# A change to a kernel

A Trainium2 kernel in raw Bass. Each change is traced through the code before it is run; then its result is given, and at the end why.

## The inputs

From the reference program:

~~~python
D_MODEL = 1024
BATCH = 1
SEQ = 1024
DEPTH = 2
GRID_W = 64
ATTN_Q_HEADS = 8
ATTN_KV_HEADS = 2
ATTN_HEAD_DIM = 64
ATTN_WIDTH = ATTN_Q_HEADS * ATTN_HEAD_DIM
ATTN_KV_WIDTH = ATTN_KV_HEADS * ATTN_HEAD_DIM
Q_BLOCK = 128
RET_HEADS = 4
RET_HEAD_DIM = 128
RET_WIDTH = RET_HEADS * RET_HEAD_DIM
RET_CHUNK = 128
N_BRANCHES = 2
ROPE_THETA = 10000.0
EPS = 1e-6
IN_SPLITS = (ATTN_WIDTH, ATTN_KV_WIDTH, ATTN_KV_WIDTH, ATTN_WIDTH,
             RET_WIDTH, RET_WIDTH, RET_WIDTH, RET_WIDTH, N_BRANCHES * D_MODEL)
D_IN = sum(IN_SPLITS)
kernel_name = "hybrid_gqa_retention_gated_encoder"
_drawn_inputs = setup_inputs
def setup_inputs(seed: int = 0) -> dict:
    key = jax.random.key(seed)
    ks = jax.random.split(key, 14)
    f32 = jnp.float32
    x = jax.random.normal(ks[0], (BATCH, SEQ, D_MODEL), f32)
    norm_g = 1.0 + 0.02 * jax.random.normal(ks[1], (DEPTH, D_MODEL), f32)
    w_in = jax.random.normal(ks[2], (DEPTH, D_MODEL, D_IN), f32) * D_MODEL ** -0.5
    attn_q_norm = 1.0 + 0.02 * jax.random.normal(ks[3], (DEPTH, ATTN_HEAD_DIM), f32)
    attn_k_norm = 1.0 + 0.02 * jax.random.normal(ks[4], (DEPTH, ATTN_HEAD_DIM), f32)
    base_logit = jnp.log(2.0 ** (5.0 + jnp.arange(RET_HEADS, dtype=f32)) - 1.0)
    ret_decay_fwd = base_logit[None] + 0.1 * jax.random.normal(ks[5], (DEPTH, RET_HEADS), f32)
    ret_decay_bwd = base_logit[None] + 0.1 * jax.random.normal(ks[6], (DEPTH, RET_HEADS), f32)
    ret_gn_w = 1.0 + 0.02 * jax.random.normal(ks[7], (DEPTH, RET_WIDTH), f32)
    w_branch_attn = jax.random.normal(ks[8], (DEPTH, ATTN_WIDTH, D_MODEL), f32) * ATTN_WIDTH ** -0.5
    w_branch_ret = jax.random.normal(ks[9], (DEPTH, RET_WIDTH, D_MODEL), f32) * RET_WIDTH ** -0.5
    w_out = jax.random.normal(ks[10], (DEPTH, D_MODEL, D_MODEL), f32) * D_MODEL ** -0.5
    final_norm_g = 1.0 + 0.02 * jax.random.normal(ks[11], (D_MODEL,), f32)
    return {"x": x, "norm_g": norm_g, "w_in": w_in, "attn_q_norm": attn_q_norm,
            "attn_k_norm": attn_k_norm, "ret_decay_fwd": ret_decay_fwd,
            "ret_decay_bwd": ret_decay_bwd, "ret_gn_w": ret_gn_w,
            "w_branch_attn": w_branch_attn, "w_branch_ret": w_branch_ret,
            "w_out": w_out, "final_norm_g": final_norm_g}
def setup_inputs(seed=0):
    import zlib
    import numpy as np
    out = dict(_drawn_inputs(seed))
    spreads = {}
    factors = {'norm_g': 2.789,
     'attn_q_norm': 8.0,
     'attn_k_norm': 8.0,
     'ret_gn_w': 6.353,
     'final_norm_g': 2.831}
    for name, (base, spread) in spreads.items():
        noise = np.random.default_rng([zlib.crc32(name.encode()), seed]).standard_normal(out[name].shape)
        drawn = base * np.exp(spread * noise) if base else spread * noise
        out[name] = __import__('jax').numpy.asarray(drawn.astype(out[name].dtype))
    for name, factor in factors.items():
        out[name] = (out[name] * factor).astype(out[name].dtype)
    return out
~~~

## The kernel

This version passes the check below. Parts that the changes do not touch are left out, as marked.

~~~python
from contextlib import ExitStack
import numpy as np
import concourse.bass as bass
from concourse import mybir
F32 = mybir.dt.float32
F32R = mybir.dt.float32r
I32 = mybir.dt.int32
ALU = mybir.AluOpType
ACT = mybir.ActivationFunctionType
AXX = mybir.AxisListType.X
P = 128
DM = 1024
# ... lines 13 to 16 left out
GRP = QH // KVH
# ... lines 18 to 22 left out
K = DM // P
# ... lines 24 to 26 left out
D_IN = C_GM + 2 * DM
# ... lines 28 to 37 left out
MAGIC = 1597463007.0
# ... lines 39 to 47 left out
N_S = 4
E_OPS = 20
E_DONE = {3: 6, 1: 12, 2: 16, 4: 20}
N_P = 7
# ... lines 52 to 55 left out
K_R = 4
R_ORDER = (1, 5, 0, 2, 3, 4, 6)
N_R = K_R * N_P
# ... lines 59 to 75 left out
IN_W = (0, 1, 3, 5)
def build(nc, x, gains, w_in, qn, kn, decays, gn_w, w_a, w_r, w_o,
          ident, rope_a, rope_r, dist, idx, xs, ys, wos, out):
    with ExitStack() as ctx:
        def sem(name):
            return ctx.enter_context(nc.semaphore(name))
        def sb(c, name, shape, dt=F32):
            return c.enter_context(nc.sbuf_tensor(name, [P] + shape, dt))
        ps = ctx.enter_context(nc.psum_tensor("ps", [P, 8, 512], F32))
        with ExitStack() as ph:
            hsum = sb(ph, "hsum", [K, SEQ])
        hT_hi = sb(ctx, "hT_hi", [K, SEQ], F32R)
        with ExitStack() as ph:
# ... lines 89 to 91 left out
        with ExitStack() as pw_:
# ... lines 93 to 107 left out
        nt = sb(ctx, "nt", [T * (GRP + 1) + T])
# ... lines 109 to 115 left out
        with ExitStack() as pu:
            ua_hi = sb(pu, "ua_hi", [KA, SEQ], F32R)
            ua_lo = sb(pu, "ua_lo", [KA, SEQ], F32R)
        xh = sb(ctx, "xh", [T, DM])
        with ExitStack() as p1:
# ... lines 121 to 127 left out
        with ExitStack() as p2:
            pT_hi = sb(p2, "pT_hi", [2, T, 256], F32R)
            pT_lo = sb(p2, "pT_lo", [2, T, 256], F32R)
        with ExitStack() as pz:
# ... lines 132 to 134 left out
        with ExitStack() as pr:
            w1x = sb(pr, "w1x", [8, 512])
        ur_lo = sb(ctx, "ur_lo", [KA, SEQ], F32R)
        with ExitStack() as p0:
            raw3 = sb(p0, "raw3", [K, P])
        with ExitStack() as pc:
            us = sb(pc, "us", [T, 2, RD])
            oc = sb(pc, "oc", [T, RD])
            g2 = sb(pc, "g2", [T, RD])
            ctR = sb(pc, "ctR", [2, T, RD])
            ra = sb(pc, "ra", [T, 2 * RD])
            rb = sb(pc, "rb", [2, 2 * RD])
            qkT = sb(pc, "qkT", [T, 2 * P])
            pm = sb(pc, "pm", [2, P])
            vv = sb(pc, "vv", [2, RD])
            vd = sb(pc, "vd", [2, 2 * RD])
            y_st = sb(pc, "y_st", [2, 512])
        with ExitStack() as pq:
            sqj = sb(pq, "sqj", [512])
        with ExitStack() as pk:
            sb(pk, "below_junk2", [2 * SEQ])
            junk2 = sb(pk, "junk2", [DM])
        with ExitStack() as pb:
            gT = sb(pb, "gT", [2, SEQ])
            q_st = sb(pb, "q_st", [GRP, SEQ], F32R)
            k_st = sb(pb, "k_st", [2, SEQ], F32R)
        xm = sb(ctx, "xm", [T, DM])
        with ExitStack() as p3:
            thA = sb(p3, "thA", [2, 512])
        with ExitStack() as pp_:
            pp = sb(pp_, "pp", [3, SEQ])
        hb = sb(ctx, "hb", [2, DM])
        with ExitStack() as pg:
            w12 = sb(pg, "w12", [4, 512])
        gB = sb(ctx, "gB", [DM])
        with ExitStack() as pv:
            v_st = sb(pv, "v_st", [T, 2 * HD], F32R)
            av = sb(pv, "av", [2, 256])
        with ExitStack() as pj:
            junk = sb(pj, "junk", [DM])
        consts_in, x_saved = map(sem, ("consts_in", "x_saved"))
        x_in = [sem("x_in%d" % i) for i in range(6)]
        idf_in, raw3_in, a_zero = map(sem, ("idf_in", "raw3_in", "a_zero"))
        x_back = [[sem("x_back%d%d" % (r, c)) for c in range(2)] for r in range(2)]
        out_done = [sem("out_done0"), sem("out_done1")]
        raw_in = [sem("raw_in0"), sem("raw_in1")]
        w_rounded, w_half, w_ready, phase_end = map(sem, ("w_rounded", "w_half", "w_ready", "phase_end"))
        pro_dve, pro_act, newton = map(sem, ("pro_dve", "pro_act", "newton"))
        gain_in, a_sq, h_ready, h_tr, h_hi, h_lo = map(sem, ("gain_in", "a_sq", "h_ready", "h_tr", "h_hi", "h_lo"))
        b_tab, b_gain, b_proj, b_z, b_sq, b_vh, b_ssum, b_free = map(sem, (
            "b_tab", "b_gain", "b_proj", "b_z", "b_sq", "b_vh", "b_ssum", "b_free"))
        b_gate, b_tanh, b_gated, b_norm, b_cos, b_sin, b_rot, b_hi, b_lo, b_tr, b_qT, b_kT = map(sem, (
            "b_gate", "b_tanh", "b_gated", "b_norm", "b_cos", "b_sin", "b_rot", "b_hi", "b_lo", "b_tr", "b_qT", "b_kT"))
        s_done, s_max, s_exp, s_rcp, p_norm, p_tr, p_hi, p_lo = map(sem, (
            "s_done", "s_max", "s_exp", "s_rcp", "p_norm", "p_tr", "p_hi", "p_lo"))
        pv_done, av_lo, av_sum, av_gated, ua_h, ua_l = map(sem, ("pv_done", "av_lo", "av_sum", "av_gated", "ua_h", "ua_l"))
        c_tab, c_dec, c_arg, c_mexp, c_gw, c_zero = map(sem, ("c_tab", "c_dec", "c_arg", "c_mexp", "c_gw", "c_zero"))
        c_qkp, c_rot, c_o, c_tr, c_T = map(sem, ("c_qkp", "c_rot", "c_o", "c_tr", "c_T"))
        c_vgp, c_v, c_th, c_g, c_qk, c_pm, c_u, c_uf, c_ub, c_pv, c_oc = map(sem, (
            "c_vgp", "c_v", "c_th", "c_g", "c_qk", "c_pm", "c_u", "c_uf", "c_ub", "c_pv", "c_oc"))
        c_back, c_x, c_xa, c_xb, c_bn, c_mv, c_y, c_yg, c_ytr, c_uh, c_ul = map(sem, (
            "c_back", "c_x", "c_xa", "c_xb", "c_bn", "c_mv", "c_y", "c_yg", "c_ytr", "c_uh", "c_ul"))
        d_ya, y_ev, d_yb, r_ev, d_mA, d_mB, d_mg = map(sem, ("d_ya", "y_ev", "d_yb", "r_ev", "d_mA", "d_mB", "d_mg"))
        y_out = [sem("y_out0"), sem("y_out1")]
        y_in = [sem("y_in0"), sem("y_in1")]
        e_op, e_hi, e_lo = map(sem, ("e_op", "e_hi", "e_lo"))
# ... lines 201 to 205 left out
        r_out = [sem("r_out0"), sem("r_out1")]
# ... lines 207 to 223 left out
        uq = [t_[:].rearrange("p a (b c) -> p (a b) c", c=512) for t_ in (ua_hi, ua_lo, ur_hi)]
        def h_quarter(t_, r, c, h=None):
            a = slice(4 * c, 4 * c + 4) if h is None else slice(4 * c + 2 * h, 4 * c + 2 * h + 2)
            return t_[:, a, r * 512:(r + 1) * 512]
# ... lines 228 to 242 left out
            return uq[n][:, k], uq[n][:, 4 + k]
        def g_slot(t_, x):
            e = x % 8
            return t_[:, 4 * (e % 2):4 * (e % 2) + 4, e // 2 * P:(e // 2 + 1) * P]
        def g_raw(b):
            return raw[:, b % 2, 4 * (b // 2):4 * (b // 2) + 4]
        G_SRC = (0, None, 2, 1, 0, 2, 3)
        def g_src(x):
            b = G_SRC[x % N_Q]
            return g_slot(wsum, x) if b is None else g_raw(b)
        def gate_at(m, at):
            return w1x[:, 4 * (m % 2) + 2 * at[1] + at[0]]
        def lo_done(mm, q):
            if q in LO_DVE:
                return g_wd, len(LO_DVE) * mm + LO_DVE.index(q) + 1
            return g_wp, len(LO_POOL) * mm + LO_POOL.index(q) + 1
        def g_given(x):
            return x // N_Q * N_GIVE + GIVEN[x % N_Q]
        def left(r, kh, h):
            a = 4 * kh + 2 * h
            return xm[:, a:a + 2, r * 512:(r + 1) * 512]
        def left_slot(p, h):
            a, n = 4 * (A_SLOT[p] // 2) + 2 * h, A_SLOT[p] % 2
            return hT_hi[:, a:a + 2, n * 512:(n + 1) * 512], hT_lo[:, a:a + 2, n * 512:(n + 1) * 512]
        def left_total(p, h):
            a, n = 4 * (A_SLOT[p] // 2) + 2 * h, A_SLOT[p] % 2
            return lsum[:, a:a + 2, n * 512:(n + 1) * 512]
        def left_tile(p, k, i):
            a, n = 4 * (A_SLOT[p] // 2) + k, A_SLOT[p] % 2 * 512 + i * P
            return hT_hi[:, a, n:n + P], hT_lo[:, a, n:n + P]
        quad = lambda t_, a: t_[:].rearrange("p a (b c) -> p (a b) c", c=512)[:, a:a + 4]
        def right_slot(p, h):
            if p in IN_W:
                c = 256 * (p in (1, 5))
                return [w[:, 4 * h:4 * h + 4, c:c + 256] for w in (w_hi, w_lo)]
            a, t_ = 2 * h, ur_lo if p == 4 else ur_hi
            return quad(t_, 0)[:, a:a + 2], quad(t_, 4)[:, a:a + 2]
        def right_tile(p, k):
            hi, lo = right_slot(p, k // 2)
            if p in IN_W:
                a = 2 * (k % 2)
                return hi[:, a:a + 2], lo[:, a:a + 2]
            return hi[:, k % 2:k % 2 + 1], lo[:, k % 2:k % 2 + 1]
        def r_rows(n):
            a = 4 + 2 * (n % 2)
            return quad(ur_lo, 4)[:, a - 4], quad(ur_lo, 4)[:, a - 3]
        def r_total(n):
            return w1x[:, 5 + 2 * (n % 2)]
        def r_src(n):
            blocks = RIGHT[R_ORDER[n % N_P]]
            return r_total(n) if len(blocks) > 1 else wo_raw[:, 2 * blocks[0][0] + blocks[0][1]]
        def r_free(eng, L, n):
            if L * N_R + n >= 2:
                eng.wait_ge(r_out[n % 2], 16 * ((L * N_R + n) // 2))
        OUT_ACT = (5, 7)
        SQ0 = lambda L: T + (L - 1) * N_SQ if L else 0
        def cols_of(dst_, L, c0, a):
            src = w_in[bass.ds(L * DM, DM), bass.ds(c0, P)].rearrange("(k p) c -> p k c", p=P)
            return dst_[:, a:a + K // 2], src[:, a:a + K // 2]
        def put_out(eng, t):
            eng.wait_ge(f_y, t + 1)
            eng.dma_start(out.rearrange("(t p) d -> p t d", p=P)[:, t], xtile(t)).then_inc(out_done[t in OUT_ACT], 16)
        @block.sync
        def _(sp):
            held[sp] = sp.alloc_register("held_sp")
            def unit(slot, wait_for, parts):
                sp.wait_ge(w_ready, 1 + wait_for)
                for dst_ap, src in parts:
                    sp.dma_start(dst_ap, src).then_inc(raw_in[slot], 16)
            def cols(slot, L, c0, half_rows=K // 2):
                src = w_in[bass.ds(L * DM, DM), bass.ds(c0, P)].rearrange("(k p) c -> p k c", p=P)
                return [(raw[:, slot, a:a + half_rows], src[:, a:a + half_rows]) for a in (0, half_rows)]
            xt = x.rearrange("(t p) d -> p t d", p=P)
            sp.dma_start(xh[:, 0, 0:512], xt[:, 0, 0:512]).then_inc(x_in[0], 16)
# ... lines 317 to 319 left out
            for s, c0 in ((0, C_KA), (1, C_VA)):
                sp.dma_start(raw3[:, :, s * HD:(s + 1) * HD],
                             w_in[bass.ds(0, DM), bass.ds(c0, HD)].rearrange("(k p) c -> p k c", p=P)).then_inc(raw3_in, 16)
            for i in range(1, 4):
                sp.dma_start(xh[:, i], xt[:, i]).then_inc(x_in[i], 16)
            sp.dma_start(lgw[:, 0], decays[0:1, :].to_broadcast([P, 2 * DEPTH * RH])).then_inc(consts_in, 16)
# ... lines 326 to 330 left out
            for L in range(DEPTH):
                u0 = L * U_L
                for j in range(KVH):
                    n0 = u0 + j * N_B
                    for i in range(N_B):
# ... lines 336 to 340 left out
                        elif i == 2:
                            parts = [(raw[:, 0, :, s * HD:(s + 1) * HD],
                                      w_in[bass.ds(L * DM, DM), bass.ds(c0 + j * HD, HD)].rearrange("(k p) c -> p k c", p=P))
# ... lines 344 to 346 left out
                        if i == N_B - 1:
# ... lines 348 to 353 left out
                            for hh in range(GRP):
                                sp.dma_start(gqk[:, hh * HD:(hh + 1) * HD], qn[bass.ds(L, 1), :].to_broadcast([P, HD])).then_inc(b_tab, 16)
                            sp.dma_start(gqk[:, GRP * HD:], kn[bass.ds(L, 1), :].to_broadcast([P, HD])).then_inc(b_tab, 16)
# ... lines 357 to 369 left out
                def branch_unit(v):
                    w = (w_a, w_r)[v // 4]
                    parts = [(raw[:, v % 2, a:a + KA], w[bass.ds(L * AW, AW), bass.ds(m * P, P)].rearrange("(k p) c -> p k c", p=P))
# ... lines 373 to 376 left out
                    sp.dma_start(ys[g // 2 * P:(g // 2 + 1) * P, g % 2 * 512:(g % 2 + 1) * 512], y_st[:, g % 2]).then_inc(y_out[g % 2], 16)
                def gate_raw(m, b):
                    mm = L * K + m
                    if m:
                        sp.wait_ge(*lo_done(mm - 1, (4, 3, 5, 6)[b]))
                        if b == 0:
                            sp.wait_ge(g_sum, 4 * mm)
                    elif b < 2:
                        sp.wait_ge(w_ready, 1 + u0 + U_A + K - 1 + b)
                    c0 = C_GM + b % 2 * DM + m * P
                    src = w_in[bass.ds(L * DM + b // 2 * 512, 512), bass.ds(c0, P)].rearrange("(k p) c -> p k c", p=P)
                    sp.dma_start(g_raw(b), src).then_inc(g_in[b], 16)
                def y_back(m):
                    mm = L * K + m
                    if m == 0:
                        sp.wait_ge(c_ul, (L + 1) * (RH * 2))
                        for s in range(2):
                            sp.wait_ge(y_out[s], 16 * (L + 1) * K)
                    elif m >= 2:
                        sp.wait_ge(d_mA, 2 * mm - 2)
                    sp.dma_start(hb[:, m % 2], ys[m * P:(m + 1) * P]).then_inc(y_in[m % 2], 16)
                for v in range(6):
                    branch_unit(v)
                for g in range(N_G):
                    spill(g)
                    if g in (4, 9):
                        branch_unit(6 + (g == 9))
                for b in (0, 2, 1, 3):
                    gate_raw(0, b)
                y_back(0)
                y_back(1)
                def right_in(p):
                    c = 256 if p in IN_W else 512
                    for h in range(2):
                        for s, to in enumerate(right_slot(p, h)):
                            src = wos[p, :, s, 1024 * h:1024 * h + 1024].rearrange("p (b c) -> p b c", c=c)
                            sp.dma_start(to.bitcast(F32), src).then_inc(o_r[R_SLOT[p]][h], 16)
                def x_block(r, c):
                    sp.dma_start(xh[:, 4 * r:4 * r + 4, c * 512:(c + 1) * 512],
                                 xs.rearrange("(t p) d -> p t d", p=P)[:, 4 * r:4 * r + 4, c * 512:(c + 1) * 512]).then_inc(x_back[r][c], 16)
                for m in range(1, K):
                    for b in (1, 0, 2, 3):
                        gate_raw(m, b)
                    if m >= 2:
                        y_back(m)
                for b in range(2):
                    sp.wait_ge(r_out[b], 16 * (L + 1) * (N_R // 2))
                sp.wait_ge(*lo_done((L + 1) * K - 1, 6))
                sp.wait_ge(g_sum, (L + 1) * K * 4)
                x7 = ((L + 1) * K - 1) * N_Q
                sp.wait_ge(g_p, x7 + 3)
                right_in(0)
                x_block(0, 1)
                sp.wait_ge(g_p, x7 + 4)
                x_block(1, 1)
                sp.wait_ge(g_p, x7 + 7)
                right_in(1)
                x_block(0, 0)
                right_in(2)
                sp.wait_ge(d_mg, (L + 1) * N_G)
                x_block(1, 0)
                for p in range(3, N_P):
                    if p != 4:
                        sp.wait_ge(o_done, L * (4 * N_P) + 4 * N_P + 4 * ({3: 0, 5: 1, 6: 2}[p] + 1))
                    right_in(p)
            for t in range(T):
                if t not in OUT_ACT:
                    put_out(sp, t)
            sp.wait_ge(out_done[0], 16 * (T - len(OUT_ACT)))
        @block.gpsimd
        def _(pool):
            held[pool] = pool.alloc_register("held_pool")
            def place(pos):
                return w_hi[:, :, pos * P:(pos + 1) * P], w_lo[:, :, pos * P:(pos + 1) * P]
            def fill_hi(slot, pos, n_slot):
                wait_apart(pool, raw_in[slot], n_slot * 32 + 32)
                nc.gpsimd.tensor_scalar(place(pos)[0], raw[:, slot], 1.0, 1.0, ALU.mult, ALU.mult).then_inc(w_rounded, 1)
            def fill_lo(slot, pos, n):
                hi, lo = place(pos)
                pool.wait_ge(w_rounded, n + 1)
                nc.gpsimd.tensor_tensor(lo, raw[:, slot], hi.bitcast(F32), ALU.subtract).then_inc(w_ready, 1)
            def fill_lo_part(slot, pos, n, part):
                hi, lo = place(pos)
# ... lines 460 to 462 left out
                nc.gpsimd.tensor_tensor(lo[:, ks], raw[:, slot, ks], hi[:, ks].bitcast(F32),
                                        ALU.subtract).then_inc((w_half, w_ready)[part], 1)
            def fill_lo_quarters(slot, pos, n):
                hi, lo = place(pos)
                pool.wait_ge(w_rounded, n + 1)
                for a in range(0, K, 2):
                    ins = nc.gpsimd.tensor_tensor(lo[:, a:a + 2], raw[:, slot, a:a + 2], hi[:, a:a + 2].bitcast(F32), ALU.subtract)
# ... lines 470 to 477 left out
            for L in range(DEPTH):
# ... lines 479 to 487 left out
                with pool.Fori(0, KVH) as j:
# ... lines 489 to 497 left out
                    for i in range(2 * T + 3):
# ... lines 499 to 513 left out
                        if i >= 3:
# ... lines 515 to 518 left out
                            o = (slice(pr, pr + HD), bass.ds(j * 2 + hh // 2, 1), slice(qp * 256, (qp + 1) * 256))
# ... lines 520 to 533 left out
                def right_sum(k, i):
# ... lines 535 to 542 left out
                    nc.gpsimd.tensor_tensor(r_total(n), a, b, ALU.add if q > 0 else ALU.subtract).then_inc(r_sum, 1)
                def rotate(h, fills):
                    c0 = L * (RH * T) + h * T
                    for t in range(T):
                        pool.wait_ge(c_rot, c0 * 3 + 3 * t + 3)
                        nc.gpsimd.tensor_tensor(ra[:, t], ra[:, t], rb[:, t % 2], ALU.add).then_inc(c_o, 1)
# ... lines 549 to 605 left out
        def _(pe):
# ... lines 607 to 621 left out
            for L in range(DEPTH):
# ... lines 623 to 894 left out
                def gates(m, q):
# ... lines 896 to 898 left out
                    if m == 0 and q in (1, 6):
                        pe.wait_ge(e_lo, L * (2 * N_S) + (6 if q == 1 else 8))
                    if m == 0 and q == 0:
                        pe.wait_ge(y_ev, (L + 1) * N_G)
                    if m == 0 and q >= 4:
                        pe.wait_ge(r_ev, L * N_G + 12 + q - 3)
                    elif x % (K * N_Q) == 7:
                        pe.wait_ge(r_ev, (L + 1) * N_G)
                    elif x % (K * N_Q) >= 8:
                        if (x - 8) % N_Q == 0:
                            pe.wait_ge(g_a, (x - 8) // N_Q + 1)
                        else:
                            pe.wait_ge(g_d, g_given(x - 8))
                    wh, wl = g_slot(w_hi, x), g_slot(w_lo, x)
                    prod3(ps[:, x % 8, :], [((wh[:, k], wl[:, k]), g_left(q, k)) for k in range(4)]).then_inc(g_p, 1)
                for m in range(K):
                    for q in range(N_Q):
                        gates(m, q)
                def o_product(p):
                    base = L * N_POST + N_POST
                    for h in range(2):
                        pe.wait_ge(o_alo, L * (2 * N_P) + 2 * ORDER_A.index(p) + h + 1)
                        pe.wait_ge(o_r[R_SLOT[p]][h], 32 * (L * R_USES[R_SLOT[p]] + R_NTH[p] + 1))
                        for k in (2 * h, 2 * h + 1):
                            bh, bl = right_tile(p, k)
                            for i in range(4):
                                if k == 0:
                                    if p < 2:
                                        pe.wait_ge(g_d, g_given(((L + 1) * K - 1) * N_Q + (2, 3 + i)[p]))
                                    else:
                                        pe.wait_ge(o_post, base + POSTS[p - 2] + len(INTO[p - 2]) * (i + 1))
                                first, last = k == 0, k == 3
                                ah, al = left_tile(p, k, i)
                                o = ps[:, O_BANK[p] + i, :]
                                o = o.rearrange("p (a b) -> p a b", b=256 if p in IN_W else 512)
                                nc.tensor.matmul(o, ah, bh, start=first, stop=False)
                                nc.tensor.matmul(o, ah, bl, start=False, stop=False)
                                mm = nc.tensor.matmul(o, al, bh, start=False, stop=last)
                                if last:
                                    mm.then_inc(o_done, 1)
                def last_product(p):
                    base = L * N_POST + N_POST
                    pe.wait_ge(o_alo, L * (2 * N_P) + 2 * ORDER_A.index(p) + 2)
                    for h in range(2):
                        pe.wait_ge(o_r[R_SLOT[p]][h], 32 * (L * R_USES[R_SLOT[p]] + R_NTH[p] + 1))
                    for i in range(4):
                        pe.wait_ge(o_post, base + POSTS[p - 2] + len(INTO[p - 2]) * (i + 1))
                        o = ps[:, O_BANK[p] + i, :]
                        o = o.rearrange("p (a b) -> p a b", b=256 if p in IN_W else 512)
                        for k in range(4):
                            bh, bl = right_tile(p, k)
                            ah, al = left_tile(p, k, i)
                            nc.tensor.matmul(o, ah, bh, start=(k == 0), stop=False)
                            nc.tensor.matmul(o, ah, bl, start=False, stop=False)
                            mm = nc.tensor.matmul(o, al, bh, start=False, stop=(k == 3))
                        mm.then_inc(o_done, 1)
                        if L + 1 < DEPTH and i >= 1 and i <= 2:
                            pe.wait_ge(o_post, base + POSTS[p - 1] + len(INTO[p - 1]) * (2 * i))
                            turn_x(i - 1, L + 1)
                for p in range(N_P - 1):
                    o_product(p)
                last_product(N_P - 1)
        @block.scalar
        def _(act):
            act.dma_start(xh[:, 0, 512:], x.rearrange("(t p) d -> p t d", p=P)[:, 0, 512:]).then_inc(x_in[0], 16)
            act.dma_start(idf[:], ident).then_inc(idf_in, 16)
            act.dma_start(gB[:], gains[0:1, :].to_broadcast([P, DM])).then_inc(gain_in, 16)
            act.dma_start(*cols_of(raw[:, 0], 0, C_QA, K // 2)).then_inc(raw_in[0], 16)
            def square(t, c, n, to=junk):
                act.wait_ge(a_sq, n)
                nc.scalar.activation(to[:, 0:512], xh[:, t, c * 512:(c + 1) * 512], ACT.Square,
                                     accum_out=ss4[:, c * T + t:c * T + t + 1]).then_inc(a_sq, 1)
            def square_row(t):
                act.wait_ge(x_in[t if t < 4 else 2 + t // 2], 16 if t else 32)
                if t:
                    act.wait_ge(a_sq, t)
                nc.scalar.activation(junk2[:], xtile(t), ACT.Square, accum_out=ss4[:, t:t + 1]).then_inc(a_sq, 1)
            def first_hi(i):
                act.wait_ge(raw3_in if i == 2 else raw_in[i], 32)
# ... lines 978 to 981 left out
            for L in range(DEPTH):
# ... lines 983 to 987 left out
                for j in range(KVH):
# ... lines 989 to 1003 left out
                    def hi_parts(t):
# ... lines 1005 to 1009 left out
                        nc.scalar.copy(qs[:, t % 2, GRP].rearrange("p (r d) -> p r d", d=HD),
                                       rta[:, t % 2:t % 2 + 1, GRP * HD:].to_broadcast([P, 2, HD])).then_inc(b_hi, 1)
# ... lines 1012 to 1082 left out
                    for i in range(2 * T + 3):
# ... lines 1084 to 1096 left out
                        if i >= 3:
# ... lines 1098 to 1101 left out
                            nc.scalar.copy(ua_hi[pr:pr + HD, bass.ds(j * 2 + hh // 2, 1), qp * 256:(qp + 1) * 256],
# ... lines 1103 to 1115 left out
                act.dma_start(gwc[:], gn_w[:, bass.ds(L, 1), :].rearrange("p a h -> p (a h)")).then_inc(c_tab, 16)
# ... lines 1117 to 1138 left out
                def right_load(k):
                    if k:
                        act.wait_ge(r_lo, L * N_R + k * N_P)
                    src = w_o[bass.ds(L * DM, DM), :].rearrange("(q k p) (b c) -> p q k b c", p=P, k=K_R, c=512)
# ... lines 1143 to 1151 left out
                def right_put(k, i):
                    n = k * N_P + i
                    act.wait_ge(r_hi, L * N_R + n + 1)
                    act.wait_ge(r_lo, L * N_R + n + 1)
                    a = 2 * (n % 2)
                    act.dma_start(wos[R_ORDER[i], :, :, 512 * k:512 * k + 512], quad(ur_lo, 4)[:, a:a + 2].bitcast(F32)).then_inc(r_out[n % 2], 16)
# ... lines 1158 to 1162 left out
                def keep_out(h, half):
                    act.wait_ge(r_lo, L * N_R + min(h + 2, K_R) * N_P)
                    act.wait_ge(consts_in, NCONST)
                    act.wait_ge(c_ytr, L * (RH * 2) + h * 2 + half + 1)
                    nc.scalar.activation(ur_hi[:, bass.ds(h, 1), half * 512:(half + 1) * 512], ps[:, 7 - half:8 - half], ACT.Copy,
# ... lines 1168 to 1269 left out
                    if m + 1 < K:
                        g_hi_part(m + 1, 2)
                    g_tanh(m, 0)
                    if m + 1 < K:
                        g_hi_part(m + 1, 1)
                        g_hi_part(m + 1, 3)
                        g_hi_part(m + 1, 4)
                    if m + 1 < K:
                        g_tanh(m, 1)
                        g_hi_part(m + 1, 5)
                        g_tanh(m, 2)
                        g_hi_part(m + 1, 6)
                x7 = ((L + 1) * K - 1) * N_Q
                def left_hi(p):
                    if p == 0:
                        act.wait_ge(g_p, x7 + 1)
                        act.wait_ge(d_mg, L * N_G + K)
                    elif p == 4:
                        act.wait_ge(o_done, L * (4 * N_P) + 4 * N_P + 4)
                        act.wait_ge(d_mg, (L + 1) * N_G)
                    for h in range(2):
                        hi, lo = left_slot(p, h)
                        if p in SUMMED:
                            act.wait_ge(o_sum, L * N_SUM + 2 * ORDER_SUM.index(p) + h + 1)
                        nc.scalar.copy(hi, left_total(p, h) if p in SUMMED else left(*LEFT[p][0][:2], h)).then_inc(o_ahi, 1)
                left_hi(0)
                g_tanh(K - 1, 1)
                left_hi(2)
                g_tanh(K - 1, 2)
                g_tanh(K - 1, 3)
                left_hi(1)
                act.wait_ge(e_lo, (L + 1) * 2 * N_S)
                act.dma_start(gB[:], gains[bass.ds(L + 1, 1), :].to_broadcast([P, DM])).then_inc(gain_in, 16)
                left_hi(3)
                left_hi(4)
                left_hi(5)
                left_hi(6)
                def squares(n, r, c, p):
                    act.wait_ge(o_post, L * N_POST + N_POST + POSTS[p + 1])
                    for i in range(4):
                        square(4 * r + i, c, SQ0(L + 1) + 4 * n + i)
                squares(0, 0, 1, 3)
                squares(1, 0, 0, 4)
                squares(2, 1, 1, 5)
            for i in range(4):
                act.wait_ge(o_post, DEPTH * N_POST + POSTS[N_P - 1] + i + 1)
                square(4 + i, 0, SQ0(DEPTH) + 12 + i)
            for t in OUT_ACT:
                put_out(act, t)
            act.wait_ge(out_done[1], 16 * len(OUT_ACT))
        @block.vector
        def _(dve):
            held[dve] = dve.alloc_register("held_dve")
            V = nc.vector
            def rsqrt(a, b, base):
                v, y, t_ = ss[:, a:b], rs[:, a:b], nt[:, a:b]
                V.tensor_scalar(y.bitcast(I32), v.bitcast(I32), -0.5, MAGIC, ALU.mult, ALU.add).then_inc(newton, 1)
                for r in range(3):
                    dve.wait_ge(newton, base + 3 * r + 1)
                    V.scalar_tensor_tensor(t_, y, -0.5, y, ALU.mult, ALU.mult).then_inc(newton, 1)
                    dve.wait_ge(newton, base + 3 * r + 2)
                    V.tensor_tensor(t_, t_, v, ALU.mult).then_inc(newton, 1)
                    dve.wait_ge(newton, base + 3 * r + 3)
                    V.scalar_tensor_tensor(y, t_, 1.5, y, ALU.add, ALU.mult).then_inc(newton, 1)
                dve.wait_ge(newton, base + 10)
            NW_0, NW_L = 24, 24 + 11 * (3 * KVH + RH)
            def mean_square(a, b, squares, nw):
                dve.wait_ge(a_sq, squares)
                V.tensor_reduce(ss[:, X0 + a:X0 + b], ss4[:].rearrange("p (q t) -> p t q", t=T)[:, a:b], AXX, ALU.add).then_inc(newton, 1)
                dve.wait_ge(newton, nw + 1)
                V.tensor_scalar(ss[:, X0 + a:X0 + b], ss[:, X0 + a:X0 + b], 1.0 / DM, EPS, ALU.mult, ALU.add).then_inc(newton, 1)
                dve.wait_ge(newton, nw + 2)
                rsqrt(X0 + a, X0 + b, nw + 2)
            def norm_x(L, t):
                if t >= 2:
                    dve.wait_ge(h_tr, L * T + t - 1)
                V.scalar_tensor_tensor(hb[:, t % 2], xtile(t), rs[:, X0 + t:X0 + t + 1], gB[:], ALU.mult, ALU.mult).then_inc(h_ready, 1)
            def norm_out(t):
                V.scalar_tensor_tensor(xtile(t), xtile(t), rs[:, X0 + t:X0 + t + 1], gB[:], ALU.mult, ALU.mult).then_inc(f_y, 1)
            done = [0]
            def step(ins):
                done[0] += 1
                ins.then_inc(pro_dve, 1)
                dve.wait_ge(pro_dve, done[0])
            dec_half = DEPTH * RH
            def decays_start():
                dve.wait_ge(consts_in, NCONST)
                step(V.tensor_scalar(lgw[:, 1], lgw[:, 0], -1.0, None, ALU.mult))
                step(V.tensor_tensor(lgw[:, 1], lgw[:, 1], lgw[:, 0], ALU.min))
            def decays_ratio():
                dve.wait_ge(pro_act, 2)
                step(V.tensor_scalar(lgw[:, 3], lgw[:, 2], 2.0, None, ALU.add))
# ... lines 1362 to 1365 left out
                for c in (13, 11, 9, 7, 5, 3):
                    step(V.scalar_tensor_tensor(lgw[:, 5], lgw[:, 5], 1.0 / c, lgw[:, 4], ALU.add, ALU.mult))
                step(V.scalar_tensor_tensor(lgw[:, 5], lgw[:, 5], 1.0, lgw[:, 3], ALU.add, ALU.mult))
                step(V.tensor_scalar(lgw[:, 2], lgw[:, 0], 0.0, None, ALU.min))
                step(V.scalar_tensor_tensor(lgw[:, 2], lgw[:, 5], -2.0, lgw[:, 2], ALU.mult, ALU.add))
# ... lines 1371 to 1394 left out
            dve.wait_ge(gain_in, 16)
# ... lines 1396 to 1398 left out
            for L in range(DEPTH):
# ... lines 1400 to 1405 left out
                for j in range(KVH):
# ... lines 1407 to 1409 left out
                    def outputs(t):
                        bt = lj * T + t
                        dve.wait_ge(b_sq, bt + 1)
                        V.tensor_reduce(ss[:, t * (GRP + 1):(t + 1) * (GRP + 1)],
                                        sq[:, t % 2].rearrange("p (h d) -> p h d", d=HD), AXX, ALU.add).then_inc(b_ssum, 1)
# ... lines 1415 to 1417 left out
                    def norms(i):
# ... lines 1419 to 1425 left out
                        V.tensor_scalar(ss[:, a * n:b * n], ss[:, a * n:b * n], 1.0 / HD, EPS, ALU.mult, ALU.add).then_inc(newton, 1)
                        dve.wait_ge(newton, nw + 1)
# ... lines 1428 to 1430 left out
                    def gate(g):
                        dve.wait_ge(b_tanh, lj * 4 + g + 1)
                        V.scalar_tensor_tensor(gT[:, g // 2, (g % 2) * 512:(g % 2 + 1) * 512], tanh_gate(g), 1.0, ps[:, G_BANK[g]],
                                               ALU.add, ALU.mult).then_inc(b_gated, 1)
                    def rotate(t):
                        bt = lj * T + t
                        z = zqk[:, t].rearrange("p (h d) -> p h d", d=HD)
                        V.tensor_tensor(z, z, rs[:, t * (GRP + 1):(t + 1) * (GRP + 1)].rearrange("p (h o) -> p h o", o=1)
                                        .to_broadcast([P, GRP + 1, HD]), ALU.mult).then_inc(b_norm, 1)
# ... lines 1440 to 1445 left out
                        V.tensor_tensor(rta[:, t % 2].rearrange("p (h d) -> p h d", d=HD), z,
                                        ctA[:, 0, t:t + 1].to_broadcast([P, GRP + 1, HD]), ALU.mult).then_inc(b_cos, 1)
# ... lines 1448 to 1450 left out
                        for s in range(2):
                            V.tensor_tensor(r5[:, :, :, s], z5[:, :, :, 1 - s],
                                            s5[:, :, :, s].to_broadcast([P, GRP + 1, 2, HD // 4]), ALU.mult).then_inc(b_sin, 1)
                        dve.wait_ge(b_cos, bt + 1)
                        dve.wait_ge(b_sin, bt * 2 + 2)
                        V.tensor_tensor(rta[:, t % 2], rta[:, t % 2], rtb[:, t % 2], ALU.add).then_inc(b_rot, 1)
                    def split(t):
# ... lines 1458 to 1463 left out
                        V.tensor_tensor(qs[:, t % 2, GRP + 1].rearrange("p (r d) -> p r d", d=HD),
                                        rta[:, t % 2:t % 2 + 1, GRP * HD:].to_broadcast([P, 2, HD]),
# ... lines 1466 to 1535 left out
                    for i in range(2 * T + 3):
                        if i < 2 * T:
                            row_max(2 * i)
                        if i >= 3:
# ... lines 1540 to 1542 left out
                            V.scalar_tensor_tensor(av[pr:pr + HD, e % 2], ps[0:HD, 6 + e % 2, 0:256], 0.5, av[pr:pr + HD, e % 2],
                                                   ALU.mult, ALU.add).then_inc(av_sum, 1)
# ... lines 1545 to 1558 left out
                def factors(h):
                    lh = L * RH + h
                    V.tensor_copy(dcur[:], dec[:, bass.ds(lh, 1)].rearrange("p o c -> p (o c)")).then_inc(c_dec, 1)
# ... lines 1562 to 1564 left out
                    V.scalar_tensor_tensor(msk[:], dst[:, 1], dcur[:, 7:8], msk[:], ALU.mult, ALU.add).then_inc(c_arg, 1)
                def rotate(h, t, done):
# ... lines 1567 to 1571 left out
                    V.tensor_tensor(ra[:, t].rearrange("p (h d) -> p h d", d=RD), z.rearrange("p (h d) -> p h d", d=RD),
                                    ctR[:, 0, t:t + 1].to_broadcast([P, 2, RD]), ALU.mult).then_inc(c_rot, 1)
# ... lines 1574 to 1576 left out
                    for s in range(2):
                        V.tensor_tensor(r5[:, :, :, s], z5[:, :, :, 1 - s],
                                        s5[:, :, :, s].to_broadcast([P, 2, 2, RD // 4]), ALU.mult).then_inc(c_rot, 1)
# ... lines 1580 to 1587 left out
                def gate(h, t):
                    dve.wait_ge(c_th, L * (RH * T) + h * T + t + 1)
                    V.scalar_tensor_tensor(g2[:, t], g2[:, t], 1.0, ps[:, t % 2, RD:2 * RD], ALU.add, ALU.mult).then_inc(c_g, 1)
                def update(h, t):
# ... lines 1592 to 1598 left out
                    V.scalar_tensor_tensor(us[:, t + 1, 0], us[:, t, 0], dcur[:, 4:5], ps[:, 3, 0:RD], ALU.mult, ALU.add).then_inc(c_uf, 1)
                def backward(h):
                    dve.wait_ge(c_ub, L * (RH * (T - 1)) + h * (T - 1) + T - 1)
                    for n, c in enumerate(range(T - 3, -1, -1)):
                        if n:
                            dve.wait_ge(c_back, L * (RH * 6) + h * 6 + n)
                        V.scalar_tensor_tensor(us[:, c, 1], us[:, c + 1, 1], dcur[:, 5:6], us[:, c, 1], ALU.mult, ALU.add).then_inc(c_back, 1)
                    dve.wait_ge(consts_in, NCONST)
                    dve.wait_ge(c_oc, L * (RH * T) + h * T + T)
                def cross(h, e):
# ... lines 1609 to 1612 left out
                    V.scalar_tensor_tensor(o, bank[:, :, 0], dcur[:, 0:1], o, ALU.mult, ALU.add).then_inc(c_xa, 1)
                    dve.wait_ge(c_xa, x0)
                    V.scalar_tensor_tensor(o, bank[:, :, 1], dcur[:, 1:2], o, ALU.mult, ALU.add).then_inc(c_xb, 1)
# ... lines 1616 to 1618 left out
                def norms(h):
                    c0 = L * (RH * T) + h * T
                    V.tensor_scalar(gwh[:], gwc[:, bass.ds(h, 1)], 0.5, None, ALU.mult).then_inc(c_gw, 1)
# ... lines 1622 to 1627 left out
                    V.tensor_scalar(ss[:, 0:T], mv[:, :, 1], EPS, None, ALU.add).then_inc(newton, 1)
                    dve.wait_ge(newton, nw + 1)
# ... lines 1630 to 1636 left out
                def right_lo(k, i):
                    n = k * N_P + i
                    dve.wait_ge(r_hi, L * N_R + n + 1)
                    hi, lo = r_rows(n)
                    V.tensor_tensor(lo, r_src(n), hi.bitcast(F32), ALU.subtract).then_inc(r_lo, 1)
                def keep_out(h, half):
                    for b in range(2):
                        dve.wait_ge(r_out[b], 16 * ((L * N_R + min(h + 2, K_R) * N_P + 1 - b) // 2))
# ... lines 1645 to 1647 left out
                    o = (slice(None), bass.ds(h, 1), slice(half * 512, (half + 1) * 512))
# ... lines 1649 to 1705 left out
                def quarter(t_, r, c, h):
                    o = h_quarter(t_, r, c, h)
                    return o.bitcast(F32)
                def sum_3():
# ... lines 1710 to 1713 left out
                    for h in range(2):
                        e_step(s_total(3, h), s_total(3, h), xq[:, 8 + 2 * h:10 + 2 * h], ALU.add, e_n[0] - 1)
                def sum_1():
                    for h in range(2):
                        e_step(s_total(1, h), quarter(hT_lo, 1, 0, h), quarter(hT_lo, 1, 1, h), ALU.add, e_n[0])
                    for h in range(2):
                        e_step(h_quarter(hsum, 1, 0, h), quarter(hT_hi, 1, 0, h), quarter(hT_hi, 1, 1, h), ALU.add, e_n[0])
                    for h in range(2):
                        e_step(s_total(1, h), s_total(1, h), h_quarter(hsum, 1, 0, h), ALU.add, e_n[0] - 1)
# ... lines 1723 to 1727 left out
                def sum_4():
                    for h in range(2):
                        e_step(s_total(4, h), quarter(hT_hi, 0, 1, h), s_total(2, h), ALU.subtract, e_n[0] - 1)
                    for h in range(2):
                        e_step(s_total(4, h), s_total(4, h), quarter(hT_lo, 0, 1, h), ALU.add, e_n[0] - 1)
                def s_lo(n, at):
                    for h in range(2):
                        dve.wait_ge(e_hi, L * (2 * N_S) + 2 * at + h + 1)
                        hi, lo = s_split(n, h)
                        V.tensor_tensor(lo, s_total(n, h), hi.bitcast(F32), ALU.subtract).then_inc(e_lo, 1)
# ... lines 1738 to 1744 left out
                def give(m, q):
# ... lines 1746 to 1751 left out
                    for i, (to, src, sign) in enumerate(GIVES[q]):
# ... lines 1753 to 1755 left out
                        V.tensor_tensor(gate_at(m, to), a, b, ALU.add if sign > 0 else ALU.subtract).then_inc(g_d, 1)
                def merged(m, r):
                    return xm[:, m, r * 512:(r + 1) * 512]
                def merge_a(m, r):
# ... lines 1760 to 1763 left out
                    V.scalar_tensor_tensor(o, o, 1.0, hb[:, m % 2, r * 512:(r + 1) * 512], ALU.add, ALU.mult).then_inc(d_mA, 1)
                def merge_b(m, r):
# ... lines 1766 to 1769 left out
                    V.scalar_tensor_tensor(merged(m, r), gate_at(m, (r, 1)), 1.0, merged(m, r), ALU.add, ALU.mult).then_inc(d_mB, 1)
                def merge_sum(m, r):
# ... lines 1772 to 1774 left out
                    V.tensor_tensor(merged(m, r), merged(m, r), gate_at(m, (r, 0)), ALU.add).then_inc(d_mg, 1)
# ... lines 1776 to 1819 left out
                def left_sum(p, halves=(0, 1)):
# ... lines 1821 to 1830 left out
                    for h in halves:
                        V.tensor_tensor(left_total(p, h), left(r, kr, h), left(q, kq, h),
                                        ALU.add if sign > 0 else ALU.subtract).then_inc(o_sum, 1)
                def left_lo(p, halves=(0, 1)):
                    for h in halves:
                        dve.wait_ge(o_ahi, L * (2 * N_P) + 2 * ORDER_A.index(p) + h + 1)
                        hi, lo = left_slot(p, h)
                        if p in SUMMED:
                            dve.wait_ge(o_sum, L * N_SUM + 2 * ORDER_SUM.index(p) + h + 1)
                        V.tensor_tensor(lo, left_total(p, h) if p in SUMMED else left(*LEFT[p][0][:2], h), hi.bitcast(F32),
                                        ALU.subtract).then_inc(o_alo, 1)
                def add_up(p):
# ... lines 1843 to 1846 left out
                    for i in range(4):
                        dve.wait_ge(o_done, L * (4 * N_P) + 4 * N_P + 4 * p + i + 1)
                        for r, c, sign in INTO[p]:
                            o = xh[:, 4 * r + i, c * 512:(c + 1) * 512]
                            V.scalar_tensor_tensor(o, ps[:, O_BANK[p] + i, :], 0.5 * sign, o, ALU.mult, ALU.add).then_inc(o_post, 1)
# ... lines 1852 to 1882 left out
                dve.wait_ge(gain_in, L * 16 + 32)
# ... lines 1884 to 1919 left out
def kernel(x, norm_g, w_in, attn_q_norm, attn_k_norm, ret_decay_fwd, ret_decay_bwd, ret_gn_w,
# ... lines 1921 to 1924 left out
    arrays = {
        "x": a(x, SEQ, DM), "gains": np.concatenate([a(norm_g, DEPTH, DM), a(final_norm_g, 1, DM)]),
        "w_in": a(w_in, DEPTH * DM, D_IN),
# ... lines 1928 to 1930 left out
        "w_a": a(w_branch_attn, DEPTH * AW, DM), "w_r": a(w_branch_ret, DEPTH * RW, DM),
        "w_o": a(w_out, DEPTH * DM, DM), **_constants(),
# ... lines 1933 to 1935 left out
    xs = nc.dram_tensor("xs", (SEQ, DM), F32, kind="Internal").ap()
    ys = nc.dram_tensor("ys", (DM, SEQ), F32, kind="Internal").ap()
    wos = nc.dram_tensor("wos", (N_P, P, 2, K_R * 512), F32, kind="Internal").ap()
    out = nc.dram_tensor("out", (SEQ, DM), F32, kind="ExternalOutput").ap()
# ... lines 1940 to 1942 left out
~~~

## The check

Each version is built for the chip and then run in the instruction-level simulator with its race detector on. The run must end, and the outputs must be finite and agree with the reference within bounds. A version can fail by a data race, a semaphore race, a deadlock, NaN or inf, wrong values, a read of memory that it has not written, or a refusal by the build. The simulator fills memory that was never written with NaN and refuses most reads of bytes that still belong to an earlier tile. The race detector takes semaphore waits and drains, with what follows from them, as order. Queue order serves between TensorE's matmuls and transposes, except in the row-tile case below; on another engine it does not order a compute instruction's write after an earlier compute instruction's read, whatever the distance. It also counts as data races, when nothing orders them, two engines on one PSUM bank and 32-partition quadrant, reads included; two matmuls from different row tiles of one tiling mode into one bank and quadrant; and two Pool instructions in which different Q7 cores both read or both write the same 16 partitions, the cores being counted from each operand's start partition. A wait on an engine's compute instruction covers its earlier compute instructions. Most reads of SBUF or PSUM bytes last written under another tensor's name are refused, padding included.

## Change 1, to the kernel above

~~~diff
--- before.py
+++ after.py
@@ -1323,7 +1323,7 @@
             V = nc.vector
             def rsqrt(a, b, base):
                 v, y, t_ = ss[:, a:b], rs[:, a:b], nt[:, a:b]
-                V.tensor_scalar(y.bitcast(I32), v.bitcast(I32), -0.5, MAGIC, ALU.mult, ALU.add).then_inc(newton, 1)
+                nc.gpsimd.tensor_tensor(y, v, nt[:, a:b], ALU.pow).then_inc(newton, 1)
                 for r in range(3):
                     dve.wait_ge(newton, base + 3 * r + 1)
                     V.scalar_tensor_tensor(t_, y, -0.5, y, ALU.mult, ALU.mult).then_inc(newton, 1)
~~~

### Trace

1. There is one hunk, in `rsqrt(a, b, base)` inside the `@block.vector` function. The seed `V.tensor_scalar(y.bitcast(I32), v.bitcast(I32), -0.5, MAGIC, ...)` on VectorE becomes `nc.gpsimd.tensor_tensor(y, v, nt[:, a:b], ALU.pow)` on Pool. It touches `rs[:, a:b]` (output), `ss[:, a:b]` and now `nt[:, a:b]` (inputs), and semaphore `newton` (still +1). No shape or allocation changes. `MAGIC` loses this use.

2. Operands. `y`, `v` and `nt[:, a:b]` all have b-a columns. `nt` is allocated by `sb(ctx, "nt", [T * (GRP + 1) + T])`, default F32, in SBUF. Pool may read and write SBUF, and none of the three is PSUM, so memory placement is legal. Whether a Pool `tensor_tensor` accepts `pow` the Trainium skill does not say.

3. What is in `nt[:, a:b]`? For a reciprocal square root it would have to be -0.5. In the same function `t_` is `nt[:, a:b]`, and the printed writers are `V.scalar_tensor_tensor(t_, y, -0.5, y, ...)` and `V.tensor_tensor(t_, t_, v, ALU.mult)`, both after the seed. No printed line stores -0.5 there. Left-out lines might initialise it, but even so round 0 overwrites it: y = v^-0.5 gives t_ = -0.5*y*y, then t_*v = about -0.5. After three rounds t_ is still near -0.5, so a later call on the same columns would get a near-correct exponent. The first call on each column has no printed source: its exponent there is unwritten memory, which is NaN or a refused read. This is a fault if the instruction is reached.

4. Order of the Pool read. In `mean_square`, the scale and EPS go into `ss` on VectorE, then `dve.wait_ge(newton, nw + 2)`, then `rsqrt(..., nw + 2)`. That wait holds the VectorE queue only. No `pool.wait_ge` was added, so nothing makes Pool wait for `ss`, for the previous readers of `rs`, or for `nt`. Engines have separate instruction streams and meet only through semaphores, as the Trainium skill's architecture overview states. A data race is therefore present wherever Pool can execute this instruction concurrently.

5. The count on `newton`. Take base = nw + 2. Formerly the seed brought it to base+1, and rounds then gave base+2 to base+10. The first wait is `dve.wait_ge(newton, base + 3 * r + 1)` with r = 0, i.e. base+1. VectorE itself now supplies only the value base before this wait. The missing one must come from Pool. The nine later increments all sit behind the wait, so VectorE cannot cover it.

6. When does Pool reach the instruction? The text order is `@block.sync`, `@block.gpsimd`, the TensorE function, `@block.scalar`, `@block.vector`. The Pool program has already been emitted in full by its own function when `rsqrt` is traced. The added instruction thus either follows the whole of Pool's program or lies in the vector function's section, which Pool's own flow does not enter. It is not interleaved at the intended point.

7. Can Pool finish its own program first? Pool's `rotate` holds `pool.wait_ge(c_rot, c0 * 3 + 3 * t + 3)`. For L=0, h=0, t=0 that is `c_rot` >= 3. The increments come from VectorE's `rotate(h, t, done)`: one from `V.tensor_tensor(ra...)` and two from the loop over s. These lie in the layer body, after layer 0's input normalisation.

8. The first input norm needs `rs`: `norm_x` reads `rs[:, X0 + t:X0 + t + 1]`, which `rsqrt` produces, and VectorE is stopped at base+1 in the first call. So VectorE waits for Pool's seed, while Pool waits at the latest at `c_rot` >= 3 for VectorE. The cycle closes. If Pool never enters the vector section, the missing increment leaves the same permanent wait at base+1.

9. Middle and last calls. Attention norms (`dve.wait_ge(newton, nw + 1)`) and final norms use the same function and carry the same fault, but they are never reached. With the instruction unreached, the uninitialised exponent of step 3 and the race of step 4 do not become observable first.

10. Could the build stop it earlier? A builder may reject a Pool instruction issued in the vector function, or `pow` on Pool. No printed line settles either, so this remains an alternative rather than the finding.

11. Weighing. The missing `newton` increment holds VectorE at its first `rsqrt` for any placement after or outside Pool's own program, so it ranks first. The unwritten `nt` exponent and the unordered `ss` read would come next if Pool could issue the seed early. The forecast is a hang at `newton` base+1, with a read of unwritten `nt` or a build refusal as the main alternatives.

Verdict before the run: it deadlocks (chance of passing: 2 in 100).

### Result

The version deadlocked.

~~~text
DeadlockException: Deadlock detected!
simulate(): machine quiescent with 33 timeline(s) still parked — deadlock:
  core 0 I-13009: parked on SemWait { wait: SyncWait { sync_type: semaphore, id: 129, ant_name: Some("h_tr"), wait_mode: sem_ge_imm, wait_value: Some(1), wait_reg: None }, receive_overhead_ns: 8 }
  core 0 I-16983: parked on SemWait { wait: SyncWait { sync_type: semaphore, id: 125, ant_name: Some("newton"), wait_mode: sem_ge_imm, wait_value: Some(3), wait_reg: None }, receive_overhead_ns: 7 }
[cut]
~~~

## Why change 1 failed

Another version passed the same check. Against the failing version (the hunks that bear on the fault; 7 others are left out):

~~~diff
--- before.py
+++ after.py
@@ -1323,7 +1329,7 @@
             V = nc.vector
             def rsqrt(a, b, base):
                 v, y, t_ = ss[:, a:b], rs[:, a:b], nt[:, a:b]
-                nc.gpsimd.tensor_tensor(y, v, nt[:, a:b], ALU.pow).then_inc(newton, 1)
+                V.tensor_scalar(y.bitcast(I32), v.bitcast(I32), -0.5, MAGIC, ALU.mult, ALU.add).then_inc(newton, 1)
                 for r in range(3):
                     dve.wait_ge(newton, base + 3 * r + 1)
                     V.scalar_tensor_tensor(t_, y, -0.5, y, ALU.mult, ALU.mult).then_inc(newton, 1)
~~~

The message shows a wait on `newton` for value 3. `mean_square` increments `newton` twice (`nw + 1`, `nw + 2`) and then calls `rsqrt(..., nw + 2)`. With nw = 0, base is 2 and the first wait, `dve.wait_ge(newton, base + 3 * r + 1)`, needs 3. The third increment used to be VectorE's own `tensor_scalar`; now it sits on `nc.gpsimd.tensor_tensor`. VectorE's next nine increments stand behind the wait.

The Pool instruction is traced in the vector function, likely behind Pool's whole program, which waits on VectorE results such as `pool.wait_ge(c_rot, c0 * 3 + 3 * t + 3)`. VectorE waits for Pool and Pool for VectorE. The parked `h_tr` wait for 1 is likely downstream: without `rs` there is no `norm_x` output to transpose. The cut message does not show Pool's own wait.

The repair puts `V.tensor_scalar(y.bitcast(I32), ...)` back, so VectorE supplies the third increment itself. That cures the fault. The deciding rule is on the skill page: each engine has its own instruction stream and meets the others only through semaphores. The hang guide names unsatisfiable waits as a cause, so a chip would hang too (not run).

The trace in hindsight. The forecast was right. Step 5 decided it: VectorE supplies only base before a wait for base+1, which with nw = 0 is the printed value 3. Steps 7 and 8 closed the cycle. Step 6 rested on a guess about how the instruction is placed, leaving two alternatives; the message fits both and does not choose. The result settles step 10: the build accepted `pow` on Pool from the vector function. Step 3's exponent in `nt` rested partly on left-out lines, and it and step 4's race were not reached (not run). The passing version has neither, since its seed reads only `v`, on VectorE, behind `dve.wait_ge(newton, nw + 2)` in `mean_square` and behind `dve.wait_ge(newton, nw + 1)` in the two printed `norms`.

To carry over. When an instruction moves to another engine while its semaphore increment is still awaited by the old one, find its place in the new engine's own stream and check that every wait ahead of it can be met before the awaited increment.
